# A change to a kernel

A Trainium2 kernel in raw Bass. Each change is traced through the code before it is run; then its result is given, and at the end why.

## The inputs

From the reference program:

~~~python
D_MODEL = 1024
BATCH = 1
SEQ = 256
DEPTH = 1
RET_HEADS = 8
RET_DK = 64
RET_DV = 128
DN_HEADS = 8
DN_DK = 128
DN_DV = 128
CHUNK = 128
SHORT_CONV = 4
FFN_CONV = 3
D_FF = 2816
ROPE_BASE = 10000.0
EPS = 1e-6
GN_EPS = 1e-5
RET_QK = RET_HEADS * RET_DK
RET_V = RET_HEADS * RET_DV
DN_QK = DN_HEADS * DN_DK
DN_V = DN_HEADS * DN_DV
SPLITS = (RET_QK, RET_QK, RET_V, RET_V, DN_QK, DN_QK, DN_V, DN_V, DN_HEADS, DN_HEADS, D_MODEL, D_MODEL)
D_IN = sum(SPLITS)
DN_CONV_CH = 2 * DN_QK + DN_V
DEPTH_2 = 2
N_META = 16
N_MIXERS = 2
EXPAND = 2
D_INNER = EXPAND * D_MODEL
RMS_EPS = 1e-6
N_RWKV_LAYERS = (DEPTH_2 + 1) // 2
N_MLA_LAYERS = DEPTH_2 // 2
RWKV_HEAD = 64
RWKV_HEADS = D_INNER // RWKV_HEAD
DECAY_LORA = 64
AAA_LORA = 64
RWKV_WIDTHS = (D_INNER, D_INNER, D_INNER, D_INNER, DECAY_LORA, AAA_LORA)
N_LERP = len(RWKV_WIDTHS)
RWKV_IN = sum(RWKV_WIDTHS)
GN_EPS_2 = 64e-5
MLA_HEADS = 16
QK_NOPE = 128
QK_ROPE = 64
V_HEAD = 128
Q_LORA = 512
KV_LORA = 256
Q_BLOCK = 128
def setup_inputs(seed=0):
    out = dict(first_inputs(seed))
    for name, value in second_inputs(seed + 1).items():
        if name != "x":
            out[name + "_2"] = value
    return out
def setup_inputs(seed=0):
    import zlib
    import numpy as np
    out = dict(_drawn_inputs(seed))
    spreads = {}
    factors = {'ffn_conv_b': 3.617,
     'rwkv_k_k_2': 3.21,
     'rwkv_ln_w_2': 2.977,
     'mla_q_norm_2': 5.043,
     'mla_kv_norm_2': 3.786,
     'rwkv_ln_b_2': 3.705}
    for name, (base, spread) in spreads.items():
        noise = np.random.default_rng([zlib.crc32(name.encode()), seed]).standard_normal(out[name].shape)
        drawn = base * np.exp(spread * noise) if base else spread * noise
        out[name] = __import__('jax').numpy.asarray(drawn.astype(out[name].dtype))
    for name, factor in factors.items():
        out[name] = (out[name] * factor).astype(out[name].dtype)
    return out
~~~

## The kernel

This version passes the check below. Parts that the changes do not touch are left out, as marked.

~~~python
from contextlib import ExitStack
import numpy as np
import concourse.bass as bass
from concourse import mybir
F32 = mybir.dt.float32
F32R = mybir.dt.float32r
ALU = mybir.AluOpType
ACT = mybir.ActivationFunctionType
AX_X = mybir.AxisListType.X
P = 128
D = 1024
DT = D // P
# ... lines 13 to 21 left out
PAIRS = RH // 2
RCH = [(0, META), (META, CH), (META + CH, CH)]
INNER = 2048
IT = INNER // P
# ... lines 26 to 41 left out
UB = 8
HALVES = 3
# ... lines 44 to 46 left out
GATES_WHOLE = 4
# ... lines 48 to 229 left out
def build(nc, xT, metaT, wstream, vecs, consts, decays, wdbda, wlora, gains, out):
    ctx = ExitStack()
    with ctx:
# ... lines 233 to 235 left out
        def S(name):
            if name not in sems:
                sems[name] = ctx.enter_context(nc.semaphore(name))
            return sems[name]
# ... lines 240 to 252 left out
        with ExitStack() as over_arena:
# ... lines 254 to 256 left out
            w_lo1 = part("w_lo1", [P, HALVES, UB * P])
            part("up_to_cols", [P, AT_COLS - AT_SCORES - HALVES * UB * P], F32)
            in_lo = part("in_lo", [P, DT, T1])
            w_hi1 = part("w_hi1", [P, HALVES, UB * P])
        with ExitStack() as over_arena:
            part("arena_start", [P, FFN_END], F32)
            w_hi2, w_lo2 = part("w_hi2", [P, HALVES, UB * P]), part("w_lo2", [P, HALVES, UB * P])
            u_hi, u_lo = part("u_hi", [P, DT, T1]), part("u_lo", [P, DT, T1])
            prod_hi, prod_lo = part("prod_hi", [P, FT, T1]), part("prod_lo", [P, FT, T1])
        with ExitStack() as over_arena:
            part("up_to_w_hi3", [P, W_HI_RW + HALVES * UB * P], F32)
# ... lines 268 to 275 left out
        with ExitStack() as over_arena:
# ... lines 277 to 279 left out
            w_hi_rw = part("w_hi_rw", [P, HALVES, UB * P])
            part("up_to_xg_lo", [P, XG_LO - W_HI_RW - HALVES * UB * P], F32)
# ... lines 282 to 297 left out
        raw = area(0, 24, T1 + 3)
# ... lines 299 to 316 left out
        decay_parts = [area(AT_SCORES + HALVES * UB * P, 3, T1), area(AT_COLS + DT * T1 + HALVES * UB * P, 2, T1),
# ... lines 318 to 354 left out
        yo = area(W_HI_RW + HALVES * UB * P, PAIRS, T2)
# ... lines 356 to 403 left out
        vt = area(taken[0], 3, INNER)
# ... lines 405 to 448 left out
        unit_start = list(range(4 * DT, 64, UB)) + list(range(128, 384, UB))
        first_units = len(unit_start)
        ffn_block = int(starts[92])
        ffn_units = ((2 * FT - UP_EARLY) * DT + DT * FT) // UB
        unit_start += [ffn_block + (UP_EARLY + i) * UB for i in range(ffn_units)]
        up_units = first_units + 2 * FT - UP_EARLY
        ffn_end = len(unit_start)
        rw_block = ffn_block + (UP_EARLY + ffn_units) * UB
        unit_start += [rw_block + i * UB for i in range(GATES_WHOLE, GATES_FIRST)]
        unit_start += [rw_block + (i + 1) * UB for i in range(GATES_FIRST, PAIRS + 3 * PAIRS)]
        rw_pairs, rw_end = ffn_end + PAIRS - GATES_WHOLE, len(unit_start)
        assert rw_block % CB == 0 and HALF_RING[0] * CB > rw_block and rw_end % 2 == 0
        head_block = NBLOCKS - 8 * IT - 4 * UB * (AH // 2)
        mla_block = head_block - (DT + 4 * DT + 4 * UB)
        unit_start += list(range(mla_block, NBLOCKS, UB))
        head_unit = rw_end + (head_block - mla_block) // UB
        out_unit = len(unit_start) - 8 * IT // UB
        assert head_block % CB == 0 and ffn_end % 2 == 0 and mla_block % UB == 0
        unit_at = {b: i for i, b in enumerate(unit_start)}
        def units_ahead(block):
            return min(rw_end + max(block - mla_block, 0) // UB + HALVES, len(unit_start))
        def down_units(b):
            return min(up_units + 3 + FT * (b + 1) // UB, ffn_end)
        def ends_output(i):
            end = unit_start[i] + UB
# ... lines 474 to 478 left out
        end_of_unit = [ends_output(i) for i in range(len(unit_start))]
# ... lines 480 to 483 left out
        def unit(i):
            at = ring_at(unit_start[i])
            whole = ring[:, at:at + UB * P]
            if i >= ffn_end:
                return whole, w_hi_rw[:, i % HALVES, :], ring_lo[:, at:at + UB * P], unit_start[i] // CB
            hi, lo = (w_hi1, w_lo1) if i < first_units else (w_hi2, w_lo2)
            return whole, hi[:, i % HALVES, :], lo[:, i % HALVES, :], unit_start[i] // CB
        def split_lo(engine, ops, i, signal):
            whole, hi, lo, c = unit(i)
            wait_loaded(engine, c)
            engine.wait_ge(S("w_hi_ready"), i + 1)
            ops.tensor_tensor(lo, whole, hi.bitcast(F32), ALU.subtract).then_inc(S(signal), 1)
        @block.sync
        def _(sp):
# ... lines 498 to 501 left out
            for c in range(NCHUNKS):
# ... lines 503 to 506 left out
                if last is not None and last * CB in unit_at and unit_at[last * CB] < ffn_end:
                    sp.wait_ge(S("w_lo_even"), unit_at[last * CB] // 2 + 1)
                    sp.wait_ge(S("w_lo_odd"), unit_at[last * CB] // 2 + 1)
# ... lines 510 to 524 left out
            for t in range(2):
                for half in range(2):
                    sp.wait_ge(S("h_tile"), 4 * DT + 2 * t + half + 1)
# ... lines 528 to 531 left out
        def _(pe):
            blk = [0]
            pn = [0]
# ... lines 535 to 544 left out
            def free_bank():
                if pn[0] >= 2:
                    pe.wait_ge(S("proj_taken"), pn[0] - 1)
                b = bank[pn[0] % 2]
                pn[0] += 1
# ... lines 550 to 557 left out
            def project_split(x_hi, x_lo, kt, signal=None, base=0, T=T1):
                b = free_bank()
                for k in range(kt):
                    j = (blk[0] - unit_start[0]) % UB
                    i = unit_at[blk[0] - j]
                    if j == 0:
                        pe.wait_ge(S(("w_lo_even", "w_lo_odd")[i % 2]), i // 2 + 1)
# ... lines 565 to 627 left out
            def ret_fill(slot):
                while ret_filled[0] < ret_fill_end(slot):
# ... lines 630 to 674 left out
            def dn_fill(upto):
                while dn_filled[0] < upto:
# ... lines 677 to 835 left out
            def fill(upto):
                while filled[0] < upto:
# ... lines 838 to 857 left out
                    else:
                        i, x = unit_at[blk[0] - k], {R_K: 0, R_R: 1, R_V: 2}[j]
                        if k == 0:
                            pe.wait_ge(S(("w_lo_even", "w_lo_odd")[i % 2]), i // 2 + 1)
# ... lines 862 to 871 left out
            def fill_out(n):
                for t, k, ends in out_blocks[outs_filled[0]:outs_filled[0] + n]:
                    if t < 2 and k == 0:
                        pe.wait_ge(S("proj_taken"), pn[0] - 1 + t)
# ... lines 876 to 952 left out
            pe.wait_ge(S("rw_zeroed"), 3)
            fill(RW_AHEAD)
            for p in range(PAIRS):
# ... lines 956 to 963 left out
                if p == PAIRS - 1:
                    assert pn[0] % 2 == 1
# ... lines 966 to 1040 left out
            pe.wait_ge(S("proj_taken"), pn[0] + 1)
# ... lines 1042 to 1050 left out
            pn[0] += 8
# ... lines 1052 to 1063 left out
            raw = pn[0]
            pe.wait_ge(S("lat_ready"), 1)
            norm(2, T2)
            for m in range(4):
                project_split(vg_hi[:, :, META:], vg_lo[:, :, META:], DT)
                if m == 0:
                    pe.wait_ge(S("proj_taken"), raw)
                    nc.tensor.matmul(bank[3][:, 0:T2], C("perm"), kr[:, 0, :], start=True, stop=True).then_inc(S("swapped"), 1)
            pe.wait_ge(S("mla_lo"), DT + 2)
            for g in range(4):
                i = unit_at[blk[0]]
                blk[0] += UB
                pe.wait_ge(S(("w_lo_even", "w_lo_odd")[i % 2]), i // 2 + 1)
                for a, n in RCH:
                    b = free_bank()
                    for k in range(2):
                        w_hi, w_lo = [x[:, 512 * k:512 * k + 512] for x in unit(i)[1:3]]
                        c_hi, c_lo = ckvn_hi[:, k, a:a + n], ckvn_lo[:, k, a:a + n]
                        nc.tensor.matmul(b[0:n, :], c_hi, w_hi, start=k == 0, stop=False)
                        nc.tensor.matmul(b[0:n, :], c_lo, w_hi, start=False, stop=False)
                        ins = nc.tensor.matmul(b[0:n, :], c_hi, w_lo, start=False, stop=k == 1)
                    ins.then_inc(S("proj_done"), 1)
                if g == 0:
                    pe.wait_ge(S("lat_ready"), 2)
                    norm(4, T1, 2)
            pe.wait_ge(S("kr_ready"), 1)
            for t in range(2):
                span = slice(META + t * P, META + (t + 1) * P)
                nc.tensor.transpose(bank[3][:, t * P:(t + 1) * P], sd[:, span], C("ident"))
                for k in range(DT):
                    ins = nc.tensor.transpose(bank[4 + 2 * t + k // 4][:, k % 4 * P:k % 4 * P + P], h[:, k, span], C("ident"))
# ... lines 1095 to 1105 stand in the diff
                    .then_inc(S("swapped"), 1)
            def project_k_q_k(pair):
                project_split(ckvn_hi, ckvn_lo, 2, T=T2)
                project_split(q_hi, q_lo, 4)
                project_split(ckvn_hi, ckvn_lo, 2, T=T2)
                in_ready[pair] = pn[0]
            def project_gate():
                project_split(vg_hi[:, :, META:], vg_lo[:, :, META:], DT)
            def scores(pair):
                pe.wait_ge(S("proj_taken"), in_ready[pair])
                pe.wait_ge(S("qr_ready"), pair + 1)
                if pair >= 1:
                    pe.wait_ge(S("at_masked"), 2 * pair)
                first, second = (0, 0, META + CH), (META + CH, P, T2)
                def plain(j, at, q0, nk, **kw):
                    return nc.tensor.matmul(bank[3 + j][:, at:at + nk], hin[:, j, 0, q0:q0 + P], hin[:, j, 1, 0:nk], **kw)
                def rotary(j, at, q0, nk, **kw):
                    r = slice(64 * j, 64 * j + 64)
                    return nc.tensor.matmul(bank[3 + j][:, at:at + nk], qr[r, pair % 2, 2, q0:q0 + P], kr[r, 1, 0:nk], **kw)
                for j in range(2):
                    plain(j, *first, start=True, stop=False)
                for j in range(2):
                    rotary(j, *first, start=False, stop=True)
                for j in range(2):
                    rotary(j, *second, start=True, stop=False)
                for j in range(2):
                    plain(j, *second, start=False, stop=True).then_inc(S("at_scores"), 1)
            def transpose_probs(hd):
                p = pr[:, hd % 2, :]
                pe.wait_ge(S("at_probs"), hd + 1)
# ... lines 1136 to 1141 left out
            def values(hd):
                pb = hd % 2
                pe.wait_ge(S("at_pT_taken"), hd + 1)
                if hd >= 1:
                    pe.wait_ge(S("at_o_taken"), hd)
                v = slice(hd * P, (hd + 1) * P)
                nc.tensor.matmul(bank[7][:, 0:T1], vt[:, 1, v], pT[:, pb, 0:T1], start=True, stop=False)
                nc.tensor.matmul(bank[7][:, P:T1], vt[:, 2, v], pT[:, pb, T1:3 * P], start=False, stop=False)
                nc.tensor.matmul(bank[7][:, 0:T1], vt[:, 0, v], pT[:, pb, 3 * P:], start=False, stop=True)\
                    .then_inc(S("at_o"), 1)
            def project_out(first, last):
                for n in range(first, last):
                    i = unit_at[blk[0]]
                    blk[0] += UB
                    half = n // 8
                    if n == 0:
                        pe.wait_ge(S("at_masked"), AH)
                    if n == 8:
                        pe.wait_ge(S("proj_taken"), pn[0])
                    pe.wait_ge(S(("w_lo_even", "w_lo_odd")[i % 2]), i // 2 + 1)
                    for j in range(2):
                        k = 2 * (n % 8) + j
                        if half == 0:
                            pe.wait_ge(S("mla_lo"), 2 + 4 + DT + k + 1)
                        w_hi, w_lo = [x[:, 512 * j:512 * j + 512] for x in unit(i)[1:3]]
                        for t in range(2):
                            tok = slice(t * P, (t + 1) * P)
                            b = last_bank[half][t]
                            nc.tensor.matmul(b[:, :], om_hi[:, k, tok], w_hi, start=k == 0, stop=False)
                            nc.tensor.matmul(b[:, :], om_lo[:, k, tok], w_hi, start=False, stop=False)
# ... lines 1172 to 1188 stand in the diff
                if more:
                    swap_q(pair + 1, raw)
                transpose_probs(b)
                if more:
                    project_k_q_k(pair + 1)
                else:
                    project_out(0, 1)
                values(b)
                if more:
                    project_gate()
            project_out(1, 16)
            assert blk[0] == NBLOCKS
        @block.scalar
        def _(act):
            taken_n = [0]
            parts_done = [0]
            chain = [0]
            def link(ins):
                chain[0] += 1
                ins.then_inc(S("act_chain"), 1)
                act.wait_ge(S("act_chain"), chain[0])
            def take(out, func=ACT.Copy, rows_=slice(0, P), n=T1, **kw):
                i = taken_n[0]
                taken_n[0] += 1
                act.wait_ge(S("proj_done"), i + 1 + parts_done[0])
                nc.scalar.activation(out, bank[i % 2][rows_, 0:n], func, **kw).then_inc(S("proj_taken"), 1)
            norm_n = [0]
            def norm_square(src, slot, T):
                nc.scalar.activation(sq[:, slot, 0:T], src, ACT.Square).then_inc(S("norm_sq"), 1)
            def norm_root(T, width):
# ... lines 1219 to 1222 left out
            def norm_of_h(base, T):
                for t in range(DT):
                    if base is not None:
                        act.wait_ge(S("h_tile"), base + t + 1)
# ... lines 1227 to 1229 left out
            def split_hi(upto):
                while split[0] < min(upto, len(unit_start)):
                    i = split[0]
                    split[0] += 1
                    whole, hi, _, c = unit(i)
                    wait_loaded(act, c)
                    if i >= HALVES:
                        act.wait_ge(*unit_used(i - HALVES))
                    nc.scalar.activation(hi, whole, ACT.Copy).then_inc(S("w_hi_ready"), 1)
            def root_table():
                nc.scalar.activation(eps_col(3), eps_col(0), ACT.Sqrt)
            def take_for_sum(outs, base):
                root_table()
                for b in range(DT + 1):
                    if b < DT:
                        if base:
                            split_hi(down_units(b))
                        take(outs[:, b, :])
                    if b >= 1:
                        act.wait_ge(S("h_tile"), base + b)
# ... lines 1250 to 1252 left out
                split_hi(first_units + 2)
# ... lines 1254 to 1264 left out
            nc.scalar.activation(sd[:, 0:1], raw[:, 0, 0:1], ACT.Sqrt)
# ... lines 1266 to 1276 left out
            split_hi(HALVES)
            act.wait_ge(S("vec_loaded"), 16)
            act.wait_ge(S("con_loaded"), 16)
            for b in range(2, 8):
                if b >= 4:
                    split_hi(b - 4 + HALVES)
                take(qkraw[:, b, :])
            for g in range(2):
                for t in range(2):
                    take(vtok[:, t, g * 512:(g + 1) * 512], n=512)
                if g == 0:
                    split_hi(4 + HALVES)
            def take_conv(b):
# ... lines 1290 to 1292 left out
                nc.scalar.activation(raw[:, b, 3:], bank[i % 2][:, 0:T1], ACT.Copy)
# ... lines 1294 to 1300 left out
            for b in range(24):
                split_hi(4 + b + HALVES)
# ... lines 1303 to 1305 left out
            for b in range(8):
                split_hi(min(28 + b + HALVES, first_units))
# ... lines 1308 to 1321 left out
            def ret_take(slot):
                while (ret_took[0] + 1) * DT <= ret_fill_end(slot):
# ... lines 1324 to 1368 left out
            def dn_take(upto):
                while (dn_took[0] + 1) * DT <= upto:
# ... lines 1371 to 1457 left out
            for m in range(2, FT):
                n = first_units + 2 * m - UP_EARLY
                split_hi(n + 3)
# ... lines 1461 to 1466 left out
                split_hi(n + 4)
# ... lines 1468 to 1471 left out
            split_hi(up_units + 3)
# ... lines 1473 to 1475 left out
            for b in range(DT):
                split_hi(down_units(b))
# ... lines 1478 to 1481 left out
                act.wait_ge(S("h_tile"), DT + b + 1)
# ... lines 1483 to 1496 left out
            split_hi(ffn_end + 1)
# ... lines 1498 to 1504 left out
            split_hi(ffn_end + HALVES)
# ... lines 1506 to 1512 left out
            for g in range(PAIRS):
# ... lines 1514 to 1522 left out
                if g < PAIRS - 1:
                    split_hi(ffn_end + max(HALVES, g))
# ... lines 1525 to 1557 left out
            def take_until(n):
                while took[0] < outs_at(n):
# ... lines 1560 to 1606 left out
            def split_rw(q, j):
                split_hi(min(rw_pairs + 3 * q + {R_K: 0, R_R: 1, R_V: 2}[j] + 1, rw_end))
            act.wait_ge(S("half_bias_ready"), 1)
            act.wait_ge(S("rw_zeroed"), 3)
# ... lines 1611 to 1655 left out
                        nc.scalar.activation(T0[:, 0:META], bank[3][:, 2 * P:2 * P + META], ACT.Copy)
                    nc.scalar.activation(Tr, bank[3][:, 0:2 * P].rearrange("p (a b) -> p a b", a=2), ACT.Copy)\
                        .then_inc(S("rw_t_taken"), 1)
                    keep_even(p, l)
                    if l + 1 < LEVELS:
                        pack(p, l + 1)
                    if p >= 1 and l % 2 == 1:
                        chain_z(p - 1, (l - 1) // 2)
                    take_until(fill_end(p, f"y{l}"))
                    if l == 2:
                        split_rw(p + 2, R_K)
                    if l == 3 and p + 1 < PAIRS:
                        exponentials(p + 1)
                    if l == 5:
                        split_rw(p + 2, R_R)
                    if p >= 1 and l % 2 == 1:
                        chain_sa(p - 1, (l - 1) // 2)
                    take_until(fill_end(p, f"delta{l}"))
                if p >= 1:
                    take_ys(p - 1)
            square(PAIRS - 2)
            deviation(PAIRS - 2)
            for c in range(3):
                chain_z(PAIRS - 1, c)
                chain_sa(PAIRS - 1, c)
            take_ys(PAIRS - 1)
            square(PAIRS - 1)
            deviation(PAIRS - 1)
            act.wait_ge(S("rw_pair_done"), PAIRS)
            parts_done[0] = OUT_PARTS
# ... lines 1686 to 1693 stand in the diff
                act.wait_ge(S("h_tile"), 3 * DT + t + 2)
                for i in (t, t + 1):
                    nc.scalar.activation(vg[:, i, :], h[:, i, :], ACT.Copy, scale=V("norm_pre_2", 8 + i)).then_inc(S("hg_ready"), 1)
                for i in (t, t + 1):
                    norm_square(h[:, i, :], i, T2)
# ... lines 1699 to 1704 stand in the diff
                act.wait_ge(S("lat_ready"), n)
                nc.scalar.activation(out, mean, ACT.Sqrt).then_inc(S("norm_sd"), 1)
            root_of(1, root_v, mean_v)
            split_ahead()
            take(kr[:, 0, :], n=T2)
            root_of(2, root_k, mean_k)
            for b in range(4):
                split_ahead()
                take_and_square(cq[:, b, :], 2 + b, T=T1)
                if b == 1:
                    for t in range(2):
                        act.wait_ge(S("cq_ready"), t + 1)
                        nc.scalar.activation(ckvn_hi[:, t, :], ckvn[:, t, :], ACT.Copy).then_inc(S("mla_hi"), 1)
            act.wait_ge(S("rw_zeroed"), 4)
            for g in range(4):
                for t, (_, n) in enumerate(RCH):
                    split_ahead()
                    take(vt[0:n, t, g * 512:(g + 1) * 512], rows_=slice(0, n), n=512)
                if g == 0:
                    root_of(3, root_q[:, 0:T1], mean_q[:, 0:T1])
                if g == 1:
# ... lines 1726 to 1734 stand in the diff
                for out, n in ((hin[:, 0, 1, :], T2), (hin[:, 1, 0, 0:T1], T1), (hin[:, 1, 1, :], T2)):
                    split_ahead()
                    take(out, n=n)
            def take_gate(hd):
                split_ahead()
                if hd >= 2:
                    act.wait_ge(S("at_o_taken"), hd - 1)
                i = taken_n[0]
                taken_n[0] += 1
                act.wait_ge(S("proj_done"), i + 1 + parts_done[0])
                nc.scalar.activation(hin[:, hd % 2, 2, 0:T1], bank[i % 2][:, 0:T1], ACT.Copy).then_inc(S("proj_taken"), 1)
            def tanh_gate(hd):
                act.wait_ge(S("at_scaled"), hd + 1)
                if hd >= 1:
                    act.wait_ge(S("at_gated"), hd)
                nc.scalar.activation(atanh, hin[:, hd % 2, 2, 0:T1], ACT.Tanh, scale=0.5).then_inc(S("at_tanh"), 1)
            def exponential(hd):
                pb = hd % 2
                act.wait_ge(S("at_max"), hd + 1)
                for i, cut in enumerate((slice(0, META + CH), slice(META + CH, SCORES))):
                    ins = nc.scalar.activation(pr[:, pb, cut], pr[:, pb, cut], ACT.Exp, scale=SCALE_A, bias=nm[:, pb, 2 + i:3 + i],
                                               accum_out=nm[:, pb, 4 + i:5 + i])
                ins.then_inc(S("at_exp"), 1)
            def take_pT(hd):
                pb = hd % 2
                act.wait_ge(S("at_pT"), hd + 1)
                nc.scalar.activation(pT[:, pb, 0:3 * P], bank[6][:, 0:3 * P], ACT.Copy)
                nc.scalar.activation(pT[:, pb, 3 * P:], bank[5][:, 0:T1], ACT.Copy).then_inc(S("at_pT_taken"), 1)
# ... lines 1763 to 1784 stand in the diff
                take_pT(b)
                if more:
                    round_out(a)
                    take_k_q_k(pair + 1)
                    take_gate(b)
            tanh_gate(AH - 1)
            round_out(AH - 1)
            split_hi(out_unit + 8 + 2)
            first_out = taken_n[0] + parts_done[0]
            for half in range(2):
                act.wait_ge(S("proj_done"), first_out + 4 * half + 4)
                for t in range(2):
                    if t:
                        act.wait_ge(S("proj_taken"), taken_n[0] + 2 * half + 1)
                    ins = nc.scalar.activation(sqf[:, 512 * t:512 * t + 512], last_bank[half][t][:, :], ACT.Square,
                                               accum_out=nm[:, half, t:t + 1])
                    ins.then_inc(S("norm_sq"), 1)
                if half == 0:
                    root_table()
                    split_hi(len(unit_start))
            act.wait_ge(S("norm_sq"), SQUARES + 4)
            act.wait_ge(S("at_max"), AH + 1)
            for t in range(2):
                ins = nc.scalar.activation(nm[:, 0, 4 + t:5 + t], nm[:, 1, t:t + 1], ACT.Sqrt, bias=nm[:, 0, 2 + t:3 + t], scale=1.0 / D)
            ins.then_inc(S("norm_sd"), 1)
        @block.vector
        def _(dve):
            chain = [0]
            V_ = nc.vector
            def link(ins):
# ... lines 1815 to 1828 left out
            V_.memset(raw[:, :, 0:3], 0.0).then_inc(S("raw_zeroed"), 1)
# ... lines 1830 to 1836 left out
            def split_even(upto):
                while 2 * evens[0] < min(upto, len(unit_start)):
                    split_lo(dve, V_, 2 * evens[0], "w_lo_even")
                    evens[0] += 1
            both = [first_units]
            def split_both(upto):
                while both[0] < upto:
                    split_lo(dve, V_, both[0], ("w_lo_even", "w_lo_odd")[both[0] % 2])
# ... lines 1845 to 1880 left out
            for s, first in enumerate(CONV_FROM):
# ... lines 1882 to 1884 left out
                for n, tap in enumerate((0, 1, 2)):
                    split_even(min(ahead + 2 * n + 2, first_units))
                    for b in range(8):
                        w = V("dn_conv_w", tap * 24 + first + b)
                        src, dst = raw[:, 8 * s + b, tap:tap + T1], conv[:, 8 * s + b, :]
# ... lines 1890 to 1962 left out
                link(V_.tensor_tensor(Ea, ATd, over(C("pair"), 4), ALU.mult))
# ... lines 1964 to 2006 left out
            def add_to_h(outs, first, base):
                for b in range(DT):
# ... lines 2009 to 2011 left out
                    V_.tensor_tensor(h[:, b, META:], h[:, b, META:], outs[:, b, :], ALU.add).then_inc(S("h_tile"), 1)
# ... lines 2013 to 2025 left out
                else:
                    dve.wait_ge(S("h_tile"), DT)
# ... lines 2028 to 2104 left out
            def final_norm(t):
                dve.wait_ge(S("norm_mix"), 3)
                V_.scalar_tensor_tensor(out=h[:, t, META:], in0=h[:, t, META:], scalar=V("g_final", t), in1=sd1,
                                        op0=ALU.mult, op1=ALU.mult).then_inc(S("h_tile"), 1)
# ... lines 2109 to 2169 left out
            def lower_rw(q, j):
                split_both(min(rw_pairs + 3 * q + {R_K: 0, R_R: 1, R_V: 2}[j] + 1, rw_end))
# ... lines 2172 to 2278 left out
                            V_.tensor_tensor(U0[p % 2][0:META, :, 8:], odd, delta, ALU.subtract)
                        else:
                            V_.tensor_tensor(after(U0p[(l + 1) % 2][0:META], l, 1), halves(odd, l), halves(delta, l), ALU.subtract)
                    odd, delta = Up[l % 2][:, 1], bank[4][:, 0:2 * P].rearrange("p (g n) -> p g n", g=4)
                    if l == LEVELS - 1:
                        ins = V_.tensor_tensor(Ur[p % 2][:, :, 64:], odd, delta, ALU.subtract)
                    else:
                        ins = V_.tensor_tensor(after(Up[(l + 1) % 2], l, 1), halves(odd, l), halves(delta, l), ALU.subtract)
                    ins.then_inc(S("rw_step"), 1)
                    if p >= 1 and l in (2, 4):
                        chain_state(p - 1, l // 2 - 1)
                    if ahead and l == 1:
                        feats_sums(p + 1)
                    elif ahead and l == 2:
                        feats_decay(p + 1)
                    elif ahead and l == 3:
                        feats_key(p + 1)
                        lower_rw(p + 2, R_K)
                    elif ahead and l == 4:
                        feats_bonus(p + 1)
                    elif ahead and l == 5:
                        feats_norm(p + 1, 1)
                    elif ahead:
                        feats_last(p + 1)
            evens[0] = rw_end // 2
            scale_norm(PAIRS - 2)
            finish(PAIRS - 2)
            for c in range(2):
                chain_state(PAIRS - 1, c)
            scale_norm(PAIRS - 1)
# ... lines 2309 to 2326 stand in the diff
                two = slice(t, t + 2)
                link(V_.tensor_tensor(h[:, two, :], h[:, two, :], over(sd[:, :], 2), ALU.mult))
                V_.tensor_tensor(h[:, two, :], h[:, two, :], mo[:, two, :], ALU.add).then_inc(S("h_tile"), 2)
# ... lines 2330 to 2335 stand in the diff
                dve.wait_ge(S("norm_sum"), sums[0])
                V_.scalar_tensor_tensor(out=out, in0=bank[2][:, 0:n], scalar=1.0 / width, in1=eps, op0=ALU.mult, op1=ALU.add)\
                  .then_inc(S("lat_ready"), 1)
# ... lines 2339 to 2363 stand in the diff
                V_.scalar_tensor_tensor(out=cqn[:, t, :], in0=cq[:, t, :], scalar=V("mla_q_norm_2", t), in1=fac_q[:, 0:T1],
# ... lines 2365 to 2371 stand in the diff
                link(V_.tensor_tensor(q[:, 1, :], q[:, 0, :], cosb[:, META:], ALU.mult))
                link(V_.tensor_tensor(q[:, 0, :], bank[2][:, 0:T1], sinb[:, META:], ALU.mult))
                V_.tensor_tensor(q[:, 2, :], q[:, 1, :], q[:, 0, :], ALU.add).then_inc(S("qr_ready"), 1)
            def gated(hd):
                g = hin[:, hd % 2, 2, 0:T1]
                dve.wait_ge(S("at_tanh"), hd + 1)
                V_.scalar_tensor_tensor(out=g, in0=atanh, scalar=1.0, in1=g, op0=ALU.add, op1=ALU.mult).then_inc(S("at_gated"), 1)
            def gate_scaled(hd):
                g = hin[:, hd % 2, 2, 0:T1]
                dve.wait_ge(S("proj_taken"), gate_taken[hd])
                V_.tensor_tensor(g, g, rs[:, META:], ALU.mult).then_inc(S("at_scaled"), 1)
            def output(hd):
                dve.wait_ge(S("at_o"), hd + 1)
                dve.wait_ge(S("at_gated"), hd + 1)
                V_.scalar_tensor_tensor(out=om[:, hd, :], in0=bank[7][:, 0:T1], scalar=0.5, in1=hin[:, hd % 2, 2, 0:T1],
                                        op0=ALU.mult, op1=ALU.mult).then_inc(S("at_o_taken"), 1)
            def mask(hd):
                p = pr[:, hd % 2, :]
                dve.wait_ge(S("at_scores"), hd + 1)
                if hd >= 2:
                    dve.wait_ge(S("at_pT"), hd - 1)
                V_.tensor_tensor(p, bank[3 + hd % 2][:, 0:SCORES], C("amask", SCORES), ALU.add).then_inc(S("at_masked"), 1)
            def maximum(hd):
                pb = hd % 2
                dve.wait_ge(S("at_masked"), hd + 1)
                V_.reduce_max(nm[:, pb, 0:1], pr[:, pb, 0:META + CH], axis=AX_X)
                link(V_.reduce_max(nm[:, pb, 1:2], pr[:, pb, META + CH:], axis=AX_X))
                V_.tensor_scalar(nm[:, pb, 2:4], nm[:, pb, 0:2], -SCALE_A, None, ALU.mult).then_inc(S("at_max"), 1)
            def scaled(hd):
                pb = hd % 2
                dve.wait_ge(S("at_exp"), hd + 1)
                link(V_.reciprocal(nm[:, pb, 6:8], nm[:, pb, 4:6]))
                for i, cut in enumerate((slice(0, META + CH), slice(META + CH, SCORES))):
                    ins = V_.tensor_scalar(pr[:, pb, cut], pr[:, pb, cut], nm[:, pb, 6 + i:7 + i], None, ALU.mult)
                ins.then_inc(S("at_probs"), 1)
            first_head = n1 + 7 + 12
            last = AH // 2 - 1
            gate_taken = [first_head + 5 + 7 * (hd // 2) + (1 if hd % 2 == 0 else 7 if hd // 2 < last else 2) for hd in range(AH)]
            def lower_out(hd):
                dve.wait_ge(S("mla_hi"), 2 + 4 + DT + hd + 1)
                V_.tensor_tensor(om_lo[:, hd, :], om[:, hd, :], om_hi[:, hd, :].bitcast(F32), ALU.subtract).then_inc(S("mla_lo"), 1)
            dve.wait_ge(S("swapped"), 3)
            for t in range(2):
                link(V_.reciprocal(nm[:, 0, t:t + 1], bank[3][:, t * P:t * P + 1]))
            for t in range(2):
# ... lines 2417 to 2451 stand in the diff
                c = slice(512 * half, 512 * half + 512)
                dve.wait_ge(S("proj_done"), first_out + 4 * half + 4)
                for t in (1, 0):
                    if t == 0:
                        dve.wait_ge(S("norm_sq"), SQUARES + 2 * half + 1)
                    V_.tensor_tensor(mo2[:, t, c], last_bank[half][t][:, :], gain_post[:, c], ALU.mult).then_inc(S("proj_taken"), 1)
# ... lines 2458 to 2464 stand in the diff
            dve.wait_ge(S("proj_taken"), gate_taken[AH - 1] + 4)
            for t in range(2):
                for half in range(2):
                    c = slice(512 * half, 512 * half + 512)
                    V_.scalar_tensor_tensor(out=h_tok[:, t, c], in0=mo2[:, t, c], scalar=nm[:, 0, 6 + t:7 + t], in1=h_tok[:, t, c],
                                            op0=ALU.mult, op1=ALU.add).then_inc(S("h_tile"), 1)
        @block.gpsimd
        def _(pool):
            for i in range(1, first_units, 2):
                split_lo(pool, nc.gpsimd, i, "w_lo_odd")
            pool.wait_ge(S("ret_decayed"), 8)
            nc.gpsimd.memset(U0w, 0.0).then_inc(S("rw_zeroed"), 1)
            pool.wait_ge(S("rw_zeroed"), 1)
            nc.gpsimd.memset(A20p, 0.0).then_inc(S("rw_zeroed"), 1)
            pool.wait_ge(S("rw_zeroed"), 2)
            nc.gpsimd.memset(T0, 0.0).then_inc(S("rw_zeroed"), 1)
            pool.wait_ge(S("rw_zeroed"), 3)
            pool.wait_ge(S("proj_done"), 92 + 2 * FT + DT)
            nc.gpsimd.memset(lo[64:128, 0, :], 0.0).then_inc(S("lo_zeroed"), 1)
# ... lines 2484 to 2496 stand in the diff
    n += [2 * DT - 1, 1] + [DT] * (PAIRS - 1)
    for p in range(PAIRS):
        n += [DT if RW_OUTS[j] > 1 else 0 for j in rw_order(p)]
    n += [len(m) * (k1 - k0) for m, k0, k1 in OUT_PIECES] + [2 * DT - 1, 1] + [DT] * 5 + [0, 0, 8] * 4
    n += [4, 4, 2, 4, 2]
    for pair in range(AH // 2):
        n += [DT] + [4, 4, 2, 4, 2] * (pair + 1 < AH // 2) + [DT]
    return n + [IT] * 8
def kernel(**inputs):
    import concourse.bacc as _bacc
    from concourse.bass_utils import run_bass_kernel_spmd as _run
    a = {k: np.asarray(v) for k, v in inputs.items()}
    two = {k: (v[0] if v.ndim == 3 else v) for k, v in a.items()}
    stream = np.zeros((NCHUNKS, P, CB, P), np.float32)
    for b, (w, r0, pieces) in enumerate(weight_order()):
        at = 0
        for c0, n in pieces:
            stream[b // CB, :, b % CB, at:at + n] = two[w][r0:r0 + P, c0:c0 + n]
            at += n
    vecs = np.zeros((P, NVEC), np.float32)
    for name, n in VECTORS:
        if name == "a_log":
            vecs[:H1, VOFF[name]] = a["dn_a_log"].reshape(-1)
        elif name == "dt_bias":
            vecs[:H1, VOFF[name]] = a["dn_dt_bias"].reshape(-1)
        else:
            vecs[:, VOFF[name]:VOFF[name] + n] = a[name].reshape(n, P).T
    consts = np.concatenate([v.astype(np.float32) for v in CONST.values()], axis=1)
    arrays = {
# ... lines 2526 to 2543 left out
~~~

## The check

Each version is built for the chip and then run in the instruction-level simulator with its race detector on. The run must end, and the outputs must be finite and agree with the reference within bounds. A version can fail by a data race, a semaphore race, a deadlock, NaN or inf, wrong values, a read of memory that it has not written, or a refusal by the build. The simulator fills memory that was never written with NaN and refuses most reads of bytes that still belong to an earlier tile. The race detector takes semaphore waits and drains, with what follows from them, as order. Queue order serves between TensorE's matmuls and transposes, except in the row-tile case below; on another engine it does not order a compute instruction's write after an earlier compute instruction's read, whatever the distance. It also counts as data races, when nothing orders them, two engines on one PSUM bank and 32-partition quadrant, reads included; two matmuls from different row tiles of one tiling mode into one bank and quadrant; and two Pool instructions in which different Q7 cores both read or both write the same 16 partitions, the cores being counted from each operand's start partition. A wait on an engine's compute instruction covers its earlier compute instructions. Most reads of SBUF or PSUM bytes last written under another tensor's name are refused, padding included.

## Change 1, to the kernel above

~~~diff
--- before.py
+++ after.py
@@ -1095,11 +1095,11 @@
             ins.then_inc(S("swapped"), 1)
             in_ready = {}
             q_hi, q_lo = cqn_hi, cqn_lo
-            def project_rope_q(pair):
+            def project_rope():
                 project_split(q_hi, q_lo, 4)
-                raw = pn[0]
+                return pn[0]
+            def project_q():
                 project_split(q_hi, q_lo, 4)
-                return raw
             def swap_q(pair, raw):
                 pe.wait_ge(S("proj_taken"), raw)
                 nc.tensor.matmul(bank[2][:, 0:T1], C("perm"), qr[:, pair % 2, 0, :], start=True, stop=True)\
@@ -1172,17 +1172,20 @@
                             ins = nc.tensor.matmul(b[:, :], om_hi[:, k, tok], w_lo, start=False, stop=k == IT - 1)
                     ins.then_inc(S("unit_used" if end_of_unit[i] is None else "proj_done"), 1)
             pe.wait_ge(S("mla_lo"), DT + 2 + 4)
-            raw = project_rope_q(0)
+            raw = project_rope()
+            project_q()
+            swap_q(0, raw)
             project_k_q_k(0)
-            swap_q(0, raw)
             for pair in range(AH // 2):
                 a, b = 2 * pair, 2 * pair + 1
                 more = pair + 1 < AH // 2
                 scores(pair)
                 project_gate()
+                if more:
+                    raw = project_rope()
                 transpose_probs(a)
                 if more:
-                    raw = project_rope_q(pair + 1)
+                    project_q()
                 else:
                     project_gate()
                 values(a)
@@ -1686,8 +1689,6 @@
             def split_ahead():
                 split_hi(units_ahead(int(starts[taken_n[0] + 1 + parts_done[0]])))
             for b, t in enumerate(OUT_ENDS + [5, 6, 7]):
-                if b == 6:
-                    split_hi(rw_end + HALVES)
                 take_and_square(mo[:, t, :], b, out_bank(t), scale=V("norm_post_2", t))
             norm_root(T2, D)
             for t in range(0, DT, 2):
@@ -1699,6 +1700,7 @@
             for t in range(DT):
                 act.wait_ge(S("hg_ready"), 2 * DT + t + 1)
                 nc.scalar.activation(vg_hi[:, t, :], vg[:, t, :], ACT.Copy).then_inc(S("mla_hi"), 1)
+            split_hi(rw_end + 2)
             for b in range(2):
                 take_and_square(ckv[:, b, :], b)
             def root_of(n, out, mean):
@@ -1726,9 +1728,10 @@
                     for t in range(4):
                         act.wait_ge(S("cq_ready"), 2 + t + 1)
                         nc.scalar.activation(cqn_hi[:, t, :], cqn[:, t, :], ACT.Copy).then_inc(S("mla_hi"), 1)
-            def take_rope_q(pair):
+            def take_rope(pair):
                 split_ahead()
                 take(qr[:, pair % 2, 0, :])
+            def take_q():
                 split_ahead()
                 take(hin[:, 0, 0, 0:T1])
             def take_k_q_k(pair):
@@ -1763,22 +1766,25 @@
             def round_out(hd):
                 act.wait_ge(S("at_o_taken"), hd + 1)
                 nc.scalar.activation(om_hi[:, hd, :], om[:, hd, :], ACT.Copy).then_inc(S("mla_hi"), 1)
-            take_rope_q(0)
+            take_rope(0)
+            take_q()
             take_k_q_k(0)
             for pair in range(AH // 2):
                 a, b = 2 * pair, 2 * pair + 1
                 more = pair + 1 < AH // 2
                 exponential(a)
+                exponential(b)
                 if pair:
                     tanh_gate(a - 1)
-                exponential(b)
                 take_gate(a)
+                if more:
+                    take_rope(pair + 1)
+                take_pT(a)
+                tanh_gate(a)
                 if pair:
                     round_out(a - 1)
-                take_pT(a)
-                tanh_gate(a)
                 if more:
-                    take_rope_q(pair + 1)
+                    take_q()
                 else:
                     take_gate(b)
                     round_out(a)
@@ -2309,18 +2315,17 @@
             finish(PAIRS - 1)
             n1 = p0 + len(RW_OUTS) * PAIRS
             n1 += 8
-            odds = [rw_end // 2]
-            def split_odd(upto):
-                while 2 * odds[0] + 1 < min(upto, len(unit_start)):
-                    split_lo(dve, V_, 2 * odds[0] + 1, "w_lo_odd")
-                    odds[0] += 1
+            low = [rw_end]
+            def split_all(upto):
+                while low[0] < min(upto, len(unit_start)):
+                    split_lo(dve, V_, low[0], ("w_lo_even", "w_lo_odd")[low[0] % 2])
+                    low[0] += 1
             def next_root():
                 norm_n[0] += 1
                 dve.wait_ge(S("norm_sd"), norm_n[0])
             def lower_rows(lo_, full, hi, n):
                 dve.wait_ge(S("mla_hi"), n)
                 V_.tensor_tensor(lo_, full, hi.bitcast(F32), ALU.subtract).then_inc(S("mla_lo"), 1)
-            split_odd(rw_end + 2)
             next_root()
             dve.wait_ge(S("proj_taken"), n1)
             for t in range(0, DT, 2):
@@ -2330,6 +2335,7 @@
             link(V_.scalar_tensor_tensor(out=eps_sd, in0=sd[:, :], scalar=EPS, in1=sd[:, :], op0=ALU.mult, op1=ALU.mult))
             for t in range(DT):
                 lower_rows(vg_lo[:, t, :], vg[:, t, :], vg_hi[:, t, :], t + 1)
+            split_all(rw_end + 1)
             sums = [4]
             def mean_of(out, n, eps, width):
                 sums[0] += 1
@@ -2339,25 +2345,29 @@
             mean_of(mean_v, T2, eps_sd, D)
             dve.wait_ge(S("lat_ready"), 1)
             link(V_.tensor_scalar(eps_v, mean_v, EPS, None, ALU.mult))
+            split_all(rw_end + 2)
             next_root()
             link(V_.reciprocal(rs[:, :], root_v))
+            split_all(rw_end + 3)
             mean_of(mean_k, T2, eps_v, 256)
+            split_all(rw_end + 4)
             next_root()
             link(V_.reciprocal(fac_k, root_k))
             for t in range(2):
                 V_.scalar_tensor_tensor(out=ckvn[:, t, :], in0=ckv[:, t, :], scalar=V("mla_kv_norm_2", t), in1=fac_k,
                                         op0=ALU.mult, op1=ALU.mult).then_inc(S("cq_ready"), 1)
-            split_odd(rw_end + 4)
             cosb, sinb = C("cos", T2), C("sin", T2)
             dve.wait_ge(S("swapped"), 2)
             link(V_.tensor_tensor(kr[:, 1, :], kr[:, 0, :], cosb, ALU.mult))
             link(V_.tensor_tensor(kr[:, 0, :], bank[3][:, 0:T2], sinb, ALU.mult))
             link(V_.tensor_tensor(kr[:, 1, :], kr[:, 1, :], kr[:, 0, :], ALU.add))
             V_.tensor_tensor(kr[:, 1, :], kr[:, 1, :], rs[:, :], ALU.mult).then_inc(S("kr_ready"), 1)
+            split_all(rw_end + 5)
             for t in range(2):
                 lower_rows(ckvn_lo[:, t, :], ckvn[:, t, :], ckvn_hi[:, t, :], DT + t + 1)
-            split_odd(rw_end + 8)
+            split_all(rw_end + 8)
             mean_of(mean_q[:, 0:T1], T1, eps_v[:, META:], 512)
+            split_all(rw_end + 9)
             next_root()
             link(V_.reciprocal(fac_q[:, 0:T1], root_q[:, 0:T1]))
             for t in range(4):
@@ -2365,7 +2375,7 @@
                                         op0=ALU.mult, op1=ALU.mult).then_inc(S("cq_ready"), 1)
             for t in range(4):
                 lower_rows(cqn_lo[:, t, :], cqn[:, t, :], cqn_hi[:, t, :], DT + 2 + t + 1)
-            split_odd(head_unit + HALVES)
+            split_all(head_unit + 2)
             def rotate_q(pair):
                 q = qr[:, pair % 2]
                 dve.wait_ge(S("swapped"), 3 + pair + 1)
@@ -2417,35 +2427,38 @@
                 for half in range(2):
                     V_.tensor_scalar(h_tok[:, t, 512 * half:512 * half + 512], bank[4 + 2 * t + half][:, :], nm[:, 0, t:t + 1], None, ALU.mult)
             rotate_q(0)
+            split_all(head_unit + 4)
             for pair in range(AH // 2):
                 a, b = 2 * pair, 2 * pair + 1
                 mask(a)
                 maximum(a)
-                if pair >= 1:
-                    gate_scaled(a - 1)
                 mask(b)
                 maximum(b)
                 scaled(a)
                 if pair >= 1:
+                    gate_scaled(a - 1)
+                scaled(b)
+                if pair >= 1:
                     gated(a - 1)
                     output(a - 1)
-                scaled(b)
                 gate_scaled(a)
-                split_odd(head_unit + 4 * pair + 5)
+                split_all(head_unit + 4 * pair + 5)
                 gated(a)
                 if pair >= 1:
                     lower_out(a - 1)
+                split_all(head_unit + 4 * pair + 6)
                 output(a)
                 if pair < last:
                     rotate_q(pair + 1)
-                split_odd(head_unit + 4 * pair + 7)
+                split_all(head_unit + 4 * pair + 7)
                 lower_out(a)
+                split_all(head_unit + 4 * pair + 8)
             gate_scaled(AH - 1)
             gated(AH - 1)
             output(AH - 1)
-            split_odd(out_unit + 3)
+            split_all(out_unit + 3)
             lower_out(AH - 1)
-            split_odd(out_unit + 8 + 2)
+            split_all(out_unit + 8 + 2)
             dve.wait_ge(S("vec_loaded"), 32)
             first_out = gate_taken[AH - 1] + OUT_PARTS
             for half in range(2):
@@ -2458,7 +2471,7 @@
                 if half == 0:
                     dve.wait_ge(S("norm_sq"), SQUARES + 2)
                     V_.tensor_scalar(nm[:, 0, 2:4], nm[:, 0, 0:2], 1.0 / D, EPS, ALU.mult, ALU.add).then_inc(S("at_max"), 1)
-                    split_odd(len(unit_start))
+                    split_all(len(unit_start))
             norm_n[0] += 1
             dve.wait_ge(S("norm_sd"), norm_n[0])
             link(V_.reciprocal(nm[:, 0, 6:8], nm[:, 0, 4:6]))
@@ -2484,13 +2497,8 @@
             pool.wait_ge(S("lo_zeroed"), 1)
             nc.gpsimd.memset(lo[0:64, 1, :], 0.0).then_inc(S("lo_zeroed"), 1)
             pool.wait_ge(S("lo_zeroed"), 2)
-            pool.wait_ge(S("w_lo_even"), rw_end // 2)
-            for i in range(rw_end, len(unit_start), 2):
-                split_lo(pool, nc.gpsimd, i, "w_lo_even")
-                if i == rw_end + 2:
-                    pool.wait_ge(S("h_tile"), 4 * DT)
-                    nc.gpsimd.memset(vt[:, 0, :], 0.0).then_inc(S("rw_zeroed"), 1)
-                    pool.wait_ge(S("rw_zeroed"), 4)
+            pool.wait_ge(S("h_tile"), 4 * DT)
+            nc.gpsimd.memset(vt[:, 0, :], 0.0).then_inc(S("rw_zeroed"), 1)
 DN_SCALE = 128 ** -0.5
 def gemm_sizes():
     n = [DT] * 8 + [0, 4 * DT] * 2 + [DT] * 56 + [DT] * 8 + [14, 2] + [DT] * 14 + [DT] * (2 * FT) + [FT] * 8
~~~

### Trace

1. The hunks, in order.
- PE helpers: `project_rope_q` becomes `project_rope` plus `project_q` (banks 0/1, `proj_taken`).
- PE head loop: `swap_q(0)` moves before `project_k_q_k(0)` (bank 2, `swapped`). The next pair's rope projection moves before `transpose_probs(a)`.
- ACT: `split_hi(rw_end + HALVES)` at `b == 6` goes. `split_hi(rw_end + 2)` appears after the `vg_hi` copies.
- ACT helpers: `take_rope` and `take_q` separate.
- ACT head loop: `exponential(b)` is earlier, `take_rope(pair + 1)` comes before `take_pT(a)`, and `round_out(a - 1)` is later.
- DVE: `split_odd` becomes `split_all`, covering both parities (`w_lo_even`, `w_lo_odd`), with many new call points.
- DVE head loop: `gate_scaled`, `gated` and `output` of head a-1 move later, and a new call `split_all(head_unit + 4 * pair + 8)` ends each pair.
- Pool: the even `split_lo` loop goes; the memset of `vt[:, 0, :]` stays behind `h_tile >= 4 * DT`.

2. Projection order. After the change PE issues gate a, rope, q, k, q, k, gate b. `gemm_sizes` gives `[DT] + [4, 4, 2, 4, 2] + [DT]`, the same order. Weight blocks and `blk[0]` stay matched.

3. Unit numbers, with r = `rw_end`. `head_block - mla_block` = 8 + 32 + 32 = 72 blocks, so `head_unit` h = r+9. With AH = 16 there are 8 pairs of 32 blocks, 4 units each. The tail is 8*16 = 128 blocks, 16 units, so `out_unit` = h+32 and the list ends at h+48. For pair p: gate a is h+2+4p, rope and q h+3+4p, k-q-k h+4+4p, gate b h+5+4p. Last pair: gate a h+30, gate b h+31.

4. Does either lo semaphore lose its meaning? DVE now raises both in unit order from r. The wait `i // 2 + 1` still names unit i, because r is even and the earlier units are already counted. `split_lo` waits `w_hi_ready >= i + 1`, so its write into the ring follows ACT's read. Closed.

5. Is the Pool memset less ordered than before? The dropped waits were `w_lo_even >= rw_end // 2` and those inside `split_lo` for r and r+2. `h_tile` at 4*DT comes from DVE after its r units and after `next_root()`, whose ACT instruction followed the old `split_hi(rw_end + HALVES)`. The remaining wait therefore covers the old lo and hi conditions. The overlay of `vt` is in lines left out. ACT still waits `rw_zeroed >= 4` before writing `vt`.

6. Can the DVE splits starve in the latent phase?
- `split_all(r+1)` needs hi of unit r, issued by `split_hi(rw_end + 2)` before the `ckv` takes.
- `split_all(r+2)` needs r+1, from the same call.
- `split_all(r+3)` and `split_all(r+4)` need r+2 and r+3, from `split_ahead()` before the `kr` take: 8 blocks gives r+1+3 = r+4. Unit r+3 needs unit r used, and r's lo is already out.
- `split_all(r+5)` needs r+4, issued before the first `cq` take, once r+1 is used.
- `split_all(r+8)` needs r+7, from the fourth `cq` take, after unit r+4 is used; its lo is from `split_all(r+5)`.
- `split_all(r+9)` needs r+8, from `vt` g = 0, t = 2, before `root_of(3)`.
- `split_all(h+2)` needs r+10, from g = 2.
All are supplied.

7. Does the moved `swap_q(0)` race or block? It waits `proj_taken >= raw`, which ACT's `take_rope(0)` satisfies with no need of k-q-k. Bank 2 was last read for `mean_q`; PE's wait `mla_lo >= DT + 2 + 4` lies after that on DVE. It closes.

8. First pair, p = 0. `split_all(h+4)` needs hi of h+3, issued before `take_q`: 80 blocks gives r+13 = h+4, after unit h is used. PE then has lo for gate a (h+2) and rope (h+3) before it needs `at_probs`. DVE puts both maxima before `scaled(a)`, so `exponential(a)` and `exponential(b)` can both run. In the pair, +5 needs h+4, present. +6 needs h+5, from `take_gate(a)`: 96 blocks gives r+15 = h+6. +7 needs h+6, from `take_q`. +8 needs h+7, from the last take of `take_k_q_k`, after unit h+4 is used; its lo came with +5. No cycle.

9. Middle pair, p = 3. PE wants h+14 and h+15 before `transpose_probs(6)`; DVE ended pair 2 with `split_all(h+16)`, covering h+15. The +20 call needs hi of h+19, and the pair's k-q-k take, ending at unit h+17's start, gives ahead h+20. Supplied. ACT's write of `qr[:, 0, 0, :]` for pair 4 follows its `at_max` wait, which covers DVE's `rotate_q` for pair 2 that read this slot.

10. Last pair, p = 7. DVE calls `split_all(h+33)`, `(h+34)`, `(h+35)`, then `split_all(h+36)`. The last call processes unit h+35, with
`engine.wait_ge(S("w_hi_ready"), i + 1)`.
Which ACT instruction supplies that hi? `more` is false, so no rope, q or k-q-k take occurs. `take_gate(a)` reaches h+31+3 = h+34, so units to h+33. `take_gate(b)` has next start at unit h+32, so `units_ahead` is h+35 and the last hi is h+34. The `min` with `len(unit_start)` = h+48 does not alter this.

11. Does ACT reach another split first? Its next work is `round_out(a)`, `take_pT(b)`, `tanh_gate(AH - 1)`, `round_out(AH - 1)`, and only then `split_hi(out_unit + 8 + 2)`. `tanh_gate(15)` executes `act.wait_ge(S("at_scaled"), 16)`. DVE has made 15 increments, heads 0 to 14. The sixteenth is `gate_scaled(AH - 1)`, placed after the loop, behind `split_all(h+36)`. DVE waits for ACT's hi of h+35 and ACT waits for DVE's gate 15.

12. Could the indexing of `starts` save it? Its definition is left out, but `starts[92]` is the FFN block start, matching the 92 GEMMs before the FFN in `gemm_sizes`; so `starts[n+1]` is the end of GEMM n. The removed code asked DVE only up to h+35 inside this pair, exactly ACT's supply, while Pool handled h+35 (even offset r+44) without blocking DVE.

13. Forecast: the cycle of steps 10 and 11 holds on every schedule, since both waits sit in fixed program order. No earlier race was found in the printed lines. The run should stop in the last head pair.

Verdict before the run: it deadlocks (chance of passing: 4 in 100).

### Result

The version deadlocked.

~~~text
DeadlockException: Deadlock detected!
simulate(): machine quiescent with 8 timeline(s) still parked — deadlock:
  Core 0: DVE waits for ACT, ACT waits for DVE.
  Core 0: DVE is stuck at I-17660 (TensorTensor, kernel.py:495): w_hi_ready (Sem220) is 202 and must be >= 203. ACT I-13980 (Activation, kernel.py:1241) would add 1, but comes 4 instructions after I-13974, where ACT is stuck; 12 more instructions would add to it.
  Core 0: ACT is stuck at I-13974 (EventSemaphore, just before kernel.py:1753): at_scaled (Sem251) is 15 and must be >= 16. DVE I-17662 (TensorTensor, kernel.py:2392) would add 1, but comes 1 instruction after I-17660, where DVE is stuck.
  Core 0: PL is stuck at I-17809 (EventSemaphore, just after kernel.py:2501): barrier_Pool_Activation_PE_DVE_SP_gather (Sem96) is 0 and must be >= 4. ACT I-17800 (Drain, just after kernel.py:1814) would add 1, but comes 39 instructions after I-13974, where ACT is stuck; 3 more instructions would add to it.
  Core 0: PE is stuck at I-10164 (EventSemaphore, just before kernel.py:1170): w_lo_even (Sem112) is 101 and must be >= 102. DVE I-17660 (TensorTensor, kernel.py:495) would add 1, but DVE is stuck at it; 6 more instructions would add to it.
  Core 0: SP is stuck at I-407 (DMACopy, kernel.py:512): proj_done (Sem111) is 363 and must be >= 364. PE I-10177 (Matmult, kernel.py:1172) would add 1, but comes 12 instructions after I-10164, where PE is stuck; 6 more instructions would add to it.
~~~

## Trying a fix

Steps 10 and 11 found this fault: `w_hi_ready` stuck at 202 of 203 is unit h+35, `at_scaled` at 15 of 16 is `gate_scaled(AH - 1)`. The pair-end split must stop at ACT's supply, `out_unit + 3`; the split after `lower_out(AH - 1)` takes h+35.

~~~diff
--- before.py
+++ after.py
@@ -2453,5 +2453,5 @@
                 split_all(head_unit + 4 * pair + 7)
                 lower_out(a)
-                split_all(head_unit + 4 * pair + 8)
+                split_all(min(head_unit + 4 * pair + 8, out_unit + 3))
             gate_scaled(AH - 1)
             gated(AH - 1)
~~~

Pairs 0 to 6 ask at most h+32, so only the last call changes, into one with nothing left to do. DVE reaches gate 15, ACT passes `tanh_gate(15)` and rounds head 15, then supplies h+35 because PE has used h+32. `project_out` meanwhile waits at h+35 without being needed by `values(15)`. Counts and space stay. The remaining risk is a race in the new order that the deadlock hid. Chance of passing: 86 in 100.

The patched version passed the check.

The run confirms that the capped call cures the cycle, with no race or wrong value behind it; the patched version was not run on a chip. No wait is added. The cap gives up only the pair-end split of the last pair, which the split after `lower_out(AH - 1)` takes over; the rest of the change stays. The pass shows no other place that needs mending for the check.

## Why change 1 failed

The rule is read from the code: a wait may stand ahead of an increment on its own queue only if the other engine can meet that wait without this increment. Before the change, the blocked unit's lo part belonged to Pool, whose waiting held up no gate on DVE. The Trainium skill's PSUM page gives ScalarE and VectorE strict FIFO queues, so a chip would hang too (not run).

The trace in hindsight. The forecast of the trace was right; steps 10 and 11 decided it and hold.

Step 5 is false in "The remaining wait therefore covers the old lo and hi conditions". The new `split_hi(rw_end + 2)` stands after the `vg_hi` copies, behind `h_tile` reaching 4 * DT, so the hi and lo of units r and r+2 are no longer covered. It does no harm in the check: the patched version keeps that Pool memset unchanged and passes.

Step 12 leaned on the left-out definition of `starts`; the unit at which DVE stopped bears its reading out. The patched version's pass settles the doubts over the moved `swap_q(0)` and the other `split_all` calls, for the simulator only.

To carry over. When one engine takes over splits that another did, and runs ahead inside a loop, compute for the last trip the highest unit it asks for against the highest its supplier issues before the supplier's next wait that only a later increment of that engine can meet. The guarded steps that supply units in earlier trips may be absent there.
